# A change to a kernel

A Trainium2 kernel in Tile. Each change is traced through the code before it is run; then its result is given, and at the end why.

## The inputs

From the reference program:

~~~python
D_MODEL = 1024
BATCH = 1
SEQ = 1024
DEPTH = 2
N_A_LAYERS = DEPTH // 2
N_B_LAYERS = DEPTH - N_A_LAYERS
GDN_HEADS = 8
GDN_DK = 128
GDN_DV = 128
GDN_KDIM = GDN_HEADS * GDN_DK
GDN_VDIM = GDN_HEADS * GDN_DV
QKV_DIM = 2 * GDN_KDIM + GDN_VDIM
GDN_PROJ_DIM = QKV_DIM + GDN_VDIM + 2 * GDN_HEADS
CONV_WIDTH = 4
CHUNK = 64
SB_HEADS = 8
SB_DH = D_MODEL // SB_HEADS
SB_DIM = SB_HEADS * SB_DH
Q_BLOCK = 128
D_FF = -(-8 * D_MODEL // (3 * 256)) * 256
EPS = 1e-6
kernel_name = "yoco_gated_deltanet_stick_breaking"
_drawn_inputs = setup_inputs
def setup_inputs(seed: int = 0) -> dict:
    key = jax.random.key(seed)
    ks = jax.random.split(key, 17)
    f32 = jnp.float32
    def dense(k, shape, fan_in, scale=1.0):
        return jax.random.normal(k, shape, f32) * (scale * fan_in ** -0.5)
    def gain(k, shape):
        return 1.0 + 0.02 * jax.random.normal(k, shape, f32)
    out_scale = (2 * DEPTH) ** -0.5
    x = jax.random.normal(ks[0], (BATCH, SEQ, D_MODEL), f32)
    attn_norm = gain(ks[1], (DEPTH, D_MODEL))
    ffn_norm = gain(ks[2], (DEPTH, D_MODEL))
    gdn_w_in = dense(ks[3], (N_A_LAYERS, D_MODEL, GDN_PROJ_DIM), D_MODEL)
    gdn_conv_w = jax.random.normal(ks[4], (N_A_LAYERS, CONV_WIDTH, QKV_DIM), f32) * CONV_WIDTH ** -0.5
    gdn_a_log = jnp.log(jax.random.uniform(ks[5], (N_A_LAYERS, GDN_HEADS), f32, 1.0, 16.0))
    dt = jnp.exp(jax.random.uniform(ks[6], (N_A_LAYERS, GDN_HEADS), f32,
                                    math.log(1e-3), math.log(1e-1)))
    gdn_dt_bias = dt + jnp.log(-jnp.expm1(-dt))
    gdn_o_gain = gain(ks[7], (N_A_LAYERS, GDN_DV))
    gdn_w_out = dense(ks[8], (N_A_LAYERS, GDN_VDIM, D_MODEL), GDN_VDIM, out_scale)
    kv_norm = gain(ks[9], (D_MODEL,))
    w_kv = dense(ks[10], (D_MODEL, 2 * SB_DIM), D_MODEL)
    k_gain = gain(ks[11], (SB_DH,))
    sb_w_q = dense(ks[12], (N_B_LAYERS, D_MODEL, SB_DIM), D_MODEL)
    sb_q_gain = gain(ks[13], (N_B_LAYERS, SB_DH))
    sb_w_out = dense(ks[14], (N_B_LAYERS, SB_DIM, D_MODEL), SB_DIM, out_scale)
    ffn_w_gu = dense(ks[15], (DEPTH, D_MODEL, 2 * D_FF), D_MODEL)
    ffn_w_down = dense(ks[16], (DEPTH, D_FF, D_MODEL), D_FF, out_scale)
    return {"x": x, "attn_norm": attn_norm, "ffn_norm": ffn_norm,
            "gdn_w_in": gdn_w_in, "gdn_conv_w": gdn_conv_w, "gdn_a_log": gdn_a_log,
            "gdn_dt_bias": gdn_dt_bias, "gdn_o_gain": gdn_o_gain, "gdn_w_out": gdn_w_out,
            "kv_norm": kv_norm, "w_kv": w_kv, "k_gain": k_gain,
            "sb_w_q": sb_w_q, "sb_q_gain": sb_q_gain, "sb_w_out": sb_w_out,
            "ffn_w_gu": ffn_w_gu, "ffn_w_down": ffn_w_down}
def setup_inputs(seed=0):
    import zlib
    import numpy as np
    out = dict(_drawn_inputs(seed))
    spreads = {}
    factors = {'attn_norm': 5.203,
     'ffn_norm': 4.965,
     'gdn_o_gain': 8.0,
     'kv_norm': 23.269,
     'k_gain': 22.451,
     'sb_q_gain': 22.782}
    for name, (base, spread) in spreads.items():
        noise = np.random.default_rng([zlib.crc32(name.encode()), seed]).standard_normal(out[name].shape)
        drawn = base * np.exp(spread * noise) if base else spread * noise
        out[name] = __import__('jax').numpy.asarray(drawn.astype(out[name].dtype))
    for name, factor in factors.items():
        out[name] = (out[name] * factor).astype(out[name].dtype)
    return out
~~~

## The kernel

This version passes the check below. Parts that the changes do not touch are left out, as marked.

~~~python
# ... lines 1 to 4 stand in the diff
from concourse.masks import make_identity
from concourse._compat import with_exitstack
F32 = mybir.dt.float32
F32R = mybir.dt.float32r
U8 = mybir.dt.uint8
AF = mybir.ActivationFunctionType
ALU = mybir.AluOpType
AX = mybir.AxisListType
PSUM = bass.MemoryType.PSUM
DRAM = bass.MemoryType.DRAM
P = 128
# ... lines 16 to 38 left out
):
    nc = tc.nc
    act, dve, pool, pe, sp = nc.scalar, nc.vector, nc.gpsimd, nc.tensor, nc.sync
    x2, out2 = x[0], out[0]
    S, D = x2.shape
    NT = S // P
    KT = D // P
    H = gdn_a_log.shape[1]
    CW = gdn_conv_w.shape[1]
    NU = gdn_conv_w.shape[2] // P
    FF = ffn_w_down.shape[1]
    NF = FF // P
    HB = S // 2
    NTH = NT // 2
    DK = P
    def pool_(name, bufs=1, space=None):
# ... lines 55 to 57 left out
    main = pool_("main")
    pu = pool_("pu", 3, PSUM)
    pi = pool_("pi", 5, PSUM)
    dpool = pool_("dpool", 1, DRAM)
    def u_tile():
        return pu.tile([P, HB], F32, tag="u", name="ups")
    def i_tile(shape=(P, 4, P)):
        return pi.tile(list(shape), F32, tag="i", name="ips")
    def n_tile(shape=(P, S)):
        return main.tile(list(shape), F32, tag="n", name="n", bufs=4)
    def x_tile(dt=F32R):
        return main.tile([P, HB], dt, tag="x", name="x", bufs=4 * KT)
# ... lines 70 to 79 left out
    def split(raw, tag, bufs, shape=None, where=None):
        shape = list(raw.shape) if shape is None else shape
        where = main if where is None else where
        hi = where.tile(shape, F32R, tag=tag, name=tag + "h", bufs=bufs)
        lo = where.tile(shape, F32R, tag=tag, name=tag + "l", bufs=bufs)
        act.copy(hi, raw)
        dve.tensor_tensor(lo, raw, hi, op=ALU.subtract)
        return hi, lo
    def raw_tile(shape):
        return main.tile(shape, F32, tag="raw", name="raw", bufs=3)
    def col_raw(w2, c0):
        raw = raw_tile([P, KT, P])
        sp.dma_start(raw, w2[:, c0 : c0 + P].rearrange("(kt p) c -> p kt c", p=P))
        return raw
    def col_unit(w2, c0, gain=None):
        raw = col_raw(w2, c0)
# ... lines 96 to 101 left out
        raw = raw_tile([P, D])
        sp.dma_start(raw, w2[r * P : (r + 1) * P, :])
        return split(raw, tag, bufs, where=where)
# ... lines 105 to 110 left out
        for kt in range(KT):
# ... lines 112 to 125 left out
        def __init__(self, units, load, ahead=2):
# ... lines 127 to 135 left out
    def run(gen):
        for _ in gen:
            pass
# ... lines 139 to 157 left out
    class Norm:
        def __init__(self, gain, odd_act=True):
            self.gain, self.odd_act, self.xT, self.hn, self.todo = gain, odd_act, [], [], []
        def tile(self, ht):
            n = n_tile()
            ss = main.tile([P, 1], F32, tag="nss", name="nss", bufs=4)
            act.activation(n, ht, AF.Square, scale=float(D) ** -0.5, accum_out=ss)
            (pool if self.odd_act else dve).tensor_scalar(ss, ss, EPS, None, op0=ALU.add)
            power = pool.tensor_tensor(ss, ss, mhalf[:, 0:1], op=ALU.pow)
            if self.odd_act and len(self.hn) % 2:
                act.activation(n, ht, AF.Copy, scale=ss)
            else:
                self.behind = (power, dve.tensor_scalar(n, ht, ss, None, op0=ALU.mult))
            self.hn.append(n)
        def half(self, n=KT):
            if not self.todo:
                self.xT.append([])
                self.todo, self.hn = [(self.hn, kt) for kt in range(KT)], []
            for hn, kt in self.todo[:n]:
                ps = i_tile()
                for j in range(NTH):
                    pe.transpose(ps[:, j, :], hn[j][:, kt * P : (kt + 1) * P], ident)
                xh, xl = x_tile(), x_tile()
                psf = ps.rearrange("p a b -> p (a b)")
                if self.gain is None:
                    act.copy(xh, psf)
                    dve.tensor_tensor(xl, psf, xh, op=ALU.subtract)
                else:
                    g = self.gain[:, kt : kt + 1]
                    act.activation(xh, psf, AF.Copy, scale=g)
                    dve.scalar_tensor_tensor(xl, psf, g, xh, op0=ALU.mult, op1=ALU.subtract)
                self.xT[-1].append((xh, xl))
            self.todo = self.todo[n:]
        def row(self, t, nh, ht):
            if nh == 1:
                self.tile(ht)
            k = (MIXER_ROWS if self.gain is not None else FFN_ROWS).get(2 * t + nh, 0)
            if k:
                self.half(k)
# ... lines 197 to 212 left out
    def out_load(oT, hd, n=S):
        raw = raw_tile([P, S])
        sp.dma_start(raw[:, :n], oT[hd][:, :n])
        return raw
    def out_hid(oT, heads, raws=None, last=None):
# ... lines 218 to 220 left out
        for hf in range(2):
            for parts, raw in zip(hid, raws):
                src = raw[:, hf * HB : (hf + 1) * HB]
                if last is not None and hf == 1 and parts is hid[-1]:
                    src = last
# ... lines 226 to 230 left out
    def out_rows(w2, heads, hp=None):
# ... lines 232 to 240 left out
    def add_into(acc):
        fresh = not acc
        def put(t, nh, ps):
            if fresh:
                if nh == 0:
                    acc.append([])
                acc[t].append(x_tile(F32))
                act.copy(acc[t][nh], ps)
            else:
                dve.tensor_tensor(acc[t][nh], acc[t][nh], ps, op=ALU.add)
        return put
    def add_rows(acc, src):
        def put(t, nh, ps):
            add(t, nh, ps)
            if nh == 0:
                rows[0] = n_tile()
                sp.dma_start(rows[0][:, :D], src[t * P : (t + 1) * P, :])
            pool.tensor_tensor(acc[t][nh], acc[t][nh], rows[0][:, nh * HB : (nh + 1) * HB], op=ALU.add)
        add, rows = add_into(acc), [None]
        return put
    def final_put(acc, h, done):
        def put(t, nh, ps):
            hs = h[t][:, nh * HB : (nh + 1) * HB]
            dve.tensor_tensor(hs, hs if acc is None else acc[t][nh], ps, op=ALU.add)
            done(t, nh, h[t])
        return put
    NW = 10
# ... lines 268 to 273 left out
                self.t[t] = self.hp.tile([P, D], F32, tag="W", name="h", bufs=NW)
            return self.t[t]
    def keep_rows(norm, dst):
        def done(t, nh, ht):
            if nh == 1:
                sp.dma_start(dst[t * P : (t + 1) * P, :], ht)
            norm.row(t, nh, ht)
        return done
    def parts_of(src, hi, lo):
        act.copy(hi, src)
        dve.tensor_tensor(lo, src, hi, op=ALU.subtract)
        return hi, lo
    class PairNorm(Norm):
        def __init__(self, gain, hp):
            super().__init__(gain)
            self.hp = hp
            self.X = {n: [None] * 4 for n in ("11", "21", "T1", "T2", "T3", "T4", "22")}
            self.raw, self.nhalf = {}, 0
        def x2(self, dt=F32R):
            return self.hp.tile([P, HB], dt, tag="x2", name="x2", bufs=NX2)
        def columns(self, hn, kt):
            ps = i_tile()
            for j in range(NTH):
                pe.transpose(ps[:, j, :], hn[j][:, kt * P : (kt + 1) * P], ident)
            return ps.rearrange("p a b -> p (a b)")
        def parts(self, name, j, src, tile_=None):
# ... lines 300 to 353 stand in the diff
             4: it.c21, 3: it.c12}[p](ps)
    def triple(ps, a, b, start, stop):
        (ah, al), (bh, bl) = a, b
        pe.matmul(ps, ah, bh, start=start, stop=False, skip_group_check=True)
        pe.matmul(ps, ah, bl, start=False, stop=False, skip_group_check=True)
        pe.matmul(ps, al, bh, start=False, stop=stop, skip_group_check=True)
    def ffn(norm, rows, w_gu, w_down, hp, done, after=None, sizes=(1, 2, 2, 2, 2, 2)):
        X = norm.X
        NPAIR = NF // 2
        def W(dt=F32):
            return hp.tile([P, 2, 4, P], dt, tag="W", name="w", bufs=NW)
        def mw(dt=F32R):
            return main.tile([P, 2, 4, P], dt, tag="w", name="w", bufs=4)
        def ev():
# ... lines 368 to 374 stand in the diff
                self.i, self.w, self.sg = i, {}, None
            def load_u(self):
                self.u = col_raw(w_gu, FF + self.i * P).rearrange("p (a b) c -> p a b c", a=2)
            def load_g(self):
# ... lines 379 to 411 stand in the diff
            def c11(self, ps):
                self.sg = n_tile()
                s = self.sg[:, 0:HB]
                dve.tensor_tensor(s, self.t1, ps, op=ALU.add)
                act.activation(s, s, AF.Silu)
            def u2(self, ps):
                self.t2 = ev()
                act.copy(self.t2, ps)
            def p5(self, ps):
                pass
            def u3(self, ps, c):
                self.t3 = ev()
                act.copy(self.t3, ps)
                dve.tensor_tensor(self.t3, self.t3, c, op=ALU.add)
            def c21(self, ps):
                s = self.sg[:, 0:HB]
                dve.tensor_tensor(s, s, ps, op=ALU.mult)
                hid[self.i] = self.sg[:, :S].rearrange("p (c b x) -> p c b x", b=2, x=P)
            def c12(self, ps):
                s = self.sg[:, HB:S]
                dve.tensor_tensor(s, self.t2, ps, op=ALU.add)
                act.activation(s, s, AF.Silu)
# ... lines 434 to 451 stand in the diff
            s = W()
# ... lines 453 to 480 stand in the diff
            gs.append(list(range(q0, q0 + n)))
            q0 += n
        NB_ = 4 * len(gs)
        h = Rows(hp)
        wd = [{} for _ in gs]
        tiles, hA, hB = {}, {}, {}
# ... lines 487 to 493 stand in the diff
            def __init__(self, gi, q):
                self.gi, self.q, self.w = gi, q, {}
                wd[gi][q] = self.w
            def load(self):
                self.r = [raw_tile([P, 2, HB]) for _ in range(2)]
                for k in range(2):
                    r0 = (2 * self.q + k) * P
                    sp.dma_start(self.r[k].rearrange("p a b -> p (a b)"), w_down[r0 : r0 + P, :])
            def sums(self):
                r = self.r
                self.src = {11: r[0][:, 0], 12: r[0][:, 1], 21: r[1][:, 0], 22: r[1][:, 1]}
                if self.gi == 0:
                    return
                t, s = (W().rearrange("p a b c -> p a (b c)") for _ in range(2))
                pool.tensor_tensor(t[:, 0], r[0][:, 1], r[0][:, 0], op=ALU.subtract)
                pool.tensor_tensor(t[:, 1], r[1][:, 1], t[:, 0], op=ALU.subtract)
                pool.tensor_tensor(s[:, 0], r[1][:, 1], r[0][:, 1], op=ALU.subtract)
                pool.tensor_tensor(s[:, 1], r[1][:, 0], t[:, 1], op=ALU.subtract)
                self.src = {1: r[0][:, 0], 2: r[1][:, 0], 3: r[1][:, 1], 5: t[:, 0], 6: t[:, 1], 7: s[:, 0],
                            4: s[:, 1]}
            def split(self, *ps):
                for p in ps:
                    self.w[p] = parts_of(self.src[p], wd_tile(self.gi), wd_tile(self.gi))
        rights = {(gi, k): Right(gi, q) for gi, g in enumerate(gs) for k, q in enumerate(g)}
        def right(gi, k, what, *a):
            r = rights.get((gi, k))
            if r is not None:
                getattr(r, what)(*a)
        def hid_load(b):
            if b >= NB_:
                return
            gi, c = divmod(b, 4)
            g = gs[gi]
            if gi == 0:
                hA[b] = [mw().rearrange("p a b x -> p (a b) x")]
# ... lines 529 to 550 stand in the diff
        class Block:
            KA = {1: 0, 2: 1, 5: 2, 6: 3}
            KB = {7: 0, 4: 1, 3: 2}
            def __init__(self, b):
                self.b = b
                self.gi, self.c = divmod(b, 4)
            def plain(self, p):
                odd, nh = p // 10 - 1, p % 10 - 1
                ps = u_tile() if odd == nh else i_tile((P, HB))
                t, w = hA[self.b][0], wd[0][gs[0][0]]
# ... lines 561 to 567 stand in the diff
                    if p in self.KA:
# ... lines 569 to 583 stand in the diff
            def finish(self, odd, nh):
                if self.gi == len(gs) - 1:
                    finish(2 * self.c + odd, nh)
            def e1(self, ps):
                self.into(ps, 0, 0)
            def c11(self, ps):
# ... lines 590 to 600 stand in the diff
                self.finish(1, 0)
            def c12(self, ps):
                self.into(ps, 0, 1)
                self.finish(0, 1)
        got = {}
        def finish(t, nh):
            got[t] = got.get(t, 0) + 1
            if after is None:
                done(t, nh, h[t])
            elif got[t] == 2:
                done(t, 1, h[t])
                after.tile(h[t])
        units = [Unit(i) for i in range(NF)]
        blocks = [Block(b) for b in range(NB_)]
        items = units + blocks
        pend = []
# ... lines 617 to 793 stand in the diff
    with tc.tile_pool(name="gdn", bufs=1) as gp:
        HALVES = {"et": 3, "kd": 3, "tmp": 3, "sz": 3, "tm": 1, "ot": 1}
        def half(tag):
            return gp.tile([P, 4, P], F32, tag=tag, name=tag, bufs=HALVES.get(tag, 2))
        def y_tile():
            return gp.tile([P, S], F32, tag="y", name="y", bufs=7)
        xs = [y_tile() for _ in range(NT)]
        def load_x(t):
            sp.dma_start(xs[t], x2[t * P : (t + 1) * P, :])
        load_x(0)
        NR1 = CW * NU
        vec1, vec2 = (half("gb")[:, 0, :] for _ in range(2))
        sp.dma_start(vec1[0:NR1], gdn_conv_w[0].rearrange("w (u p) -> (w u) p", p=P))
        rows2 = []
        for src in (attn_norm, ffn_norm, kv_norm, gdn_o_gain, k_gain, sb_q_gain):
            ap = src if len(src.shape) == 1 else src.rearrange("a b -> (a b)")
            rows2.append(ap.rearrange("(r p) -> r p", p=P))
        offs, r0 = [], 0
        for i, ap in enumerate(rows2):
            if i % 2 == 0:
                load_x(1 + i // 2)
            sp.dma_start(vec2[r0 : r0 + ap.shape[0]], ap)
# ... lines 816 to 829 left out
        units = [(hd, n) for hd in range(H) for n in "kvqz"]
# ... lines 831 to 841 left out
        g_ffn = [gain_cols(1, j, KT) for j in range(2)]
        g_kv = gain_cols(2, 0, KT)
        g_k = gain_cols(4, 0, 1)
        norm = Norm(g_attn[0], False)
        xT = norm.xT
        for t in range(NTH):
            norm.tile(xs[t])
# ... lines 849 to 858 left out
        k0 = split(raw0, "w", 4)
        la = Lookahead(units[1:], lambda u: col_unit(wi, (first[u[1]] + u[0]) * P), 1)
        for t in range(NTH, NT):
            norm.tile(xs[t])
# ... lines 863 to 873 left out
        BB = 16
# ... lines 875 to 920 left out
        def small(tag, bufs=4):
# ... lines 922 to 1105 left out
        pend, last_og = [], [None]
# ... lines 1107 to 1111 left out
            og = main.tile([P, 4, P], F32, tag="og", name="og")
# ... lines 1113 to 1133 left out
        act.activation(sp2, sp2, AF.Exp, scale=-1.0)
# ... lines 1135 to 1167 left out
        groups = [(0, 1), (2, 3), (4, 5), (6, 7)]
        acc = []
        def filler():
            yield from unit_steps(len(units) - 1)
            w2 = gdn_w_out[0]
            ws = out_rows(w2, groups[0][:1])
            raws = [out_load(oT0, hd) for hd in groups[0]]
            yield from unit_steps(1)
            hid = out_hid(oT0, groups[0], raws)
            ws += out_rows(w2, groups[0][1:])
            for i in range(3):
                steps = down_steps(hid, ws, add_rows(acc, x2) if i == 2 else add_into(acc))
                if i < 2:
                    out, steps = with_next(steps, out_hid, oT0, groups[i + 1])
                yield from steps
                if i < 2:
                    hid, ws = out[0], out_rows(w2, groups[i + 1])
        fill = filler()
# ... lines 1186 to 1188 left out
        for k, it in enumerate(items):
            streams = [(scan_steps(*it), SCAN), (part(fill, 2 * UNIT), 2 * UNIT)]
            if k + 1 < len(items):
                streams.append((next_steps(k + 1), PREP))
            else:
                streams.append((late(), 4 * UNIT))
# ... lines 1195 to 1218 stand in the diff
        tc.keep_in_program_order(act.preload_act_table_set("natural_log_exp_and_others"))
        def sb_tile(tag, nm):
            return ap_.tile([P, S], F32R, tag=tag, name=nm, bufs=4 if tag != "v" else 3)
        posts, clock = [], [0]
        POST, SCALE, BACK = 3000, 2000, 3000
        def post(delay, fn, *args):
            posts.append((clock[0] + delay, fn, args))
            posts.sort(key=lambda p: p[0])
        def with_posts(gen):
            for cost in gen:
                clock[0] += cost
                yield cost
                while posts and posts[0][0] <= clock[0]:
                    _, fn, args = posts.pop(0)
                    yield fn(*args)
        def flush():
            while posts:
                _, fn, args = posts.pop(0)
# ... lines 1237 to 1243 left out
            sq = main.tile([P, 4, P], F32, tag="og", name="sq")
# ... lines 1245 to 1252 left out
        def q_take(hd):
            hi, lo = sb_tile("q", "qh"), sb_tile("q", "ql")
            ss = ap_.tile([P, NT], F32, tag="ssq", name="ssq", bufs=2)
            f = f_tile(hd)
            def norm(hf):
# ... lines 1258 to 1266 left out
        def k_take(hd):
            f = f_tile(hd)
            hi, lo = sb_tile("k", "kh"), sb_tile("k", "kl")
            qkv[hd, "k"] = (hi, lo)
            def norm(hf):
# ... lines 1272 to 1276 left out
            def scale(hf, tps, ss):
# ... lines 1278 to 1394 left out
        src = {"q": (sb_w_q[0], 0, g_attn[1]), "k": (w_kv, 0, g_kv), "v": (w_kv, H, g_kv)}
        units = [(hd, n) for hd in range(H) for n in "kqv"]
# ... lines 1397 to 1399 left out
        def head_all(hd):
# ... lines 1401 to 1404 left out
            for take in takes:
                last = hd == H - 1 and take is takes[-1]
# ... lines 1407 to 1411 left out
        groups = [(0, 1), (2, 3), (4, 5), (6, 7)]
        acc = []
        def tail():
            g0, g1 = groups[:2]
            w2 = sb_w_out[0]
# ... lines 1417 to 1419 left out
            hid = out_hid(oT1, g0, raws)
            ws += out_rows(w2, g0[1:])
            yield 0
            ws1 = []
            def with_rows(steps):
                for i, cost in enumerate(steps):
                    yield cost
                    if i == 4:
                        ws1.extend(row_unit(w2, hd, tag, 4, ap_) for hd, tag in zip(g1, "kq"))
            out, steps = with_next(down_steps(hid, ws, add_into(acc)), out_hid, oT1, g1)
            yield from with_rows(steps)
            yield from down_steps(out[0], ws1, add_rows(acc, hsp))
        fill = tail()
        run(qkv_steps(0))
        flush()
        for hd in range(H):
            if hd + 1 < H:
                merge((sb_steps(hd), ATT), (qkv_steps(hd + 1), QKV))
            else:
                flush()
                merge((sb_steps(hd), ATT), (part(fill, 3 * UNIT), 3 * UNIT))
# ... lines 1441 to 1450 stand in the diff
def kernel(**inputs):
    import numpy as _np
    import concourse.bacc as _bacc
    import concourse.tile as _tile
    from concourse import mybir as _mybir
    from concourse.bass_utils import run_bass_kernel_spmd as _run
    nc = _bacc.Bacc("TRN2", target_bir_lowering=False, num_devices=1)
    arrays, args = {}, []
    for name in _INS:
        a = _np.ascontiguousarray(inputs[name])
        arrays[f"in_{name}_dram"] = a
        args.append(nc.dram_tensor(f"in_{name}_dram", a.shape, _mybir.dt.from_np(a.dtype), kind="ExternalInput").ap())
    for i, (shape, dtype) in enumerate(_OUTS):
        dt = _mybir.dt.from_np(_np.dtype(dtype))
        args.append(nc.dram_tensor(f"out_{i}_dram", shape, dt, kind="ExternalOutput").ap())
# ... lines 1466 to 1468 left out
    got = tuple(r.results[0][f"out_{i}_dram"] for i in range(len(_OUTS)))
    return got[0]
~~~

## The check

Each version is built for the chip and then run in the instruction-level simulator with its race detector on. The run must end, and the outputs must be finite and agree with the reference within bounds. A version can fail by a data race, a semaphore race, a deadlock, NaN or inf, wrong values, a read of memory that it has not written, or a refusal by the build. The simulator fills memory that was never written with NaN and refuses most reads of bytes that still belong to an earlier tile. Tile gives a tile its slot at its first write; tiles of one tag take their slots in the order in which the code first writes them, while other ready work may be reordered; a deadlock over slots is found when the kernel is built.

## Change 1, to the kernel above

~~~diff
--- before.py
+++ after.py
@@ -1,4 +1,5 @@
 from contextlib import ExitStack
+from itertools import chain
 import concourse.bass as bass
 import concourse.tile as tile
 from concourse import mybir
@@ -300,54 +301,50 @@
             tile_ = x_tile if tile_ is None else tile_
             self.X[name][j] = parts_of(src, tile_(), tile_())
         def half(self, n=KT):
-            g = lambda kt: self.gain[:, kt : kt + 1]
-            if self.nhalf == 0:
-                if not self.todo:
-                    self.todo, self.hn = [(self.hn, kt) for kt in range(KT)], []
-                for hn, kt in self.todo[:n]:
-                    r = self.x2(F32)
-                    act.activation(r, self.columns(hn, kt), AF.Copy, scale=g(kt))
-                    self.raw[kt] = r
-                    self.parts(("11", "21")[kt // 4], kt % 4, r, self.x2)
-                self.todo = self.todo[n:]
-                if not self.todo:
-                    self.nhalf = 1
-                return
-            hn, self.hn = self.hn, []
-            rr = [self.hp.tile([P, 2, HB], F32, tag="W", name="r2", bufs=NW) for _ in range(4)]
-            tt = []
-            for j in range(4):
-                r = rr[j]
-                act.activation(r[:, 0], self.columns(hn, j), AF.Copy, scale=g(j))
-                t1, t2 = x_tile(F32), x_tile(F32)
-                pool.tensor_tensor(t1, r[:, 0], self.raw[j], op=ALU.subtract)
-                act.activation(r[:, 1], self.columns(hn, 4 + j), AF.Copy, scale=g(4 + j))
-                dve.tensor_tensor(t2, r[:, 1], t1, op=ALU.subtract)
-                tt.append((t1, t2))
-            for j in range(4):
-                self.parts("T2", j, tt[j][1])
-            for j in range(4):
-                pool.tensor_tensor(rr[j][:, 0], rr[j][:, 1], rr[j][:, 0], op=ALU.subtract)
-                self.parts("T1", j, tt[j][0])
-            for j in range(4):
-                self.parts("T3", j, rr[j][:, 0])
-                pool.tensor_tensor(rr[j][:, 0], self.raw[4 + j], tt[j][1], op=ALU.subtract)
-            for j in range(4):
-                self.parts("22", j, rr[j][:, 1], self.x2)
-            for j in range(4):
-                self.parts("T4", j, rr[j][:, 0])
+            if not self.todo:
+                self.todo, self.hn = [(self.hn, kt) for kt in range(KT)], []
+            for hn, kt in self.todo[:n]:
+                r = self.x2(F32)
+                act.activation(r, self.columns(hn, kt), AF.Copy, scale=self.gain[:, kt : kt + 1])
+                self.raw[kt] = r
+                self.parts(("11", "21")[kt // 4], kt % 4, r, self.x2)
+            self.todo = self.todo[n:]
+        def second_ready(self):
+            return len(self.raw) == KT and len(self.hn) == NTH
+        def second(self, j):
+            rr = [x_tile(F32), x_tile(F32)]
+            t1 = x_tile(F32)
+            t2 = x_tile(F32) if j else main.tile([P, HB], F32, tag="og", name="t2")
+            for k, r in enumerate(rr):
+                kt = 4 * k + j
+                act.activation(r, self.columns(self.hn, kt), AF.Copy, scale=self.gain[:, kt : kt + 1])
+            dve.tensor_tensor(t1, rr[0], self.raw[j], op=ALU.subtract)
+            dve.tensor_tensor(t2, rr[1], t1, op=ALU.subtract)
+            self.parts("T2", j, t2)
+            self.tt = getattr(self, "tt", []) + [(*rr, t1, t2)]
+        def side5(self, j):
+            self.parts("T1", j, self.tt[j][2])
+        def side347(self, j):
+            r12, r22, _, t2 = self.tt[j]
+            dve.tensor_tensor(r12, r22, r12, op=ALU.subtract)
+            self.parts("T3", j, r12)
+            dve.tensor_tensor(t2, self.raw[4 + j], t2, op=ALU.subtract)
+            self.parts("22", j, r22, self.x2)
+        def side4(self, j):
+            self.parts("T4", j, self.tt[j][3])
     class Seven:
-        ORDER = (1, -3, -4, 6, 2, 5, 7)
         def __init__(self, items):
             self.items, self.bank = items, {}
-        def step(self, i, p, out=True):
+        def step(self, *a):
+            run(self.steps(*a))
+        def steps(self, i, p, out=True):
             it = self.items(i)
             key, start = {1: ("B", True), 6: ("B", False), 7: ("B", False), 4: ("B", False),
                           2: ("A", True), 5: ("C", True), 3: ("C", False)}[p]
             if start:
                 self.bank[i, key] = i_tile((P, HB)) if key == "B" else u_tile()
             ps = self.bank[i, key]
-            it.products(p, ps, start, p in (2, 3, 4))
+            yield from it.products(p, ps, start, p in (2, 3, 4))
             if p == 2 and not out:
                 return
             {1: it.e1, 2: it.c11, 6: it.u2, 5: it.p5, 7: lambda q: it.u3(q, self.bank[i, "C"]),
@@ -368,7 +365,7 @@
             return hp.tile([P, HB], F32, tag="ev", name="ev", bufs=4)
         hid = {}
         hsa = [dpool.tile([4, P, 8, P], F32, name="hsa") for _ in range(NPAIR)]
-        hsb = [dpool.tile([4, P, 3, P], F32, name="hsb") for _ in range(NPAIR)]
+        hsb = [dpool.tile([4, P, 6, P], F32, name="hsb") for _ in range(NPAIR)]
         class Unit:
             XN = {1: "11", 2: "21", 3: "22", 4: "T4", 5: "T1", 6: "T2", 7: "T3"}
             def __init__(self, i):
@@ -379,33 +376,30 @@
                 self.g = col_raw(w_gu, self.i * P).rearrange("p (a b) c -> p a b c", a=2)
             def sum12(self):
                 self.s = W()
-                pool.tensor_tensor(self.s[:, 0], self.u[:, 0], self.u[:, 1], op=ALU.add)
-                pool.tensor_tensor(self.s[:, 1], self.s[:, 0], self.g[:, 0], op=ALU.subtract)
+                dve.tensor_tensor(self.s[:, 0], self.u[:, 0], self.u[:, 1], op=ALU.add)
+                dve.tensor_tensor(self.s[:, 1], self.s[:, 0], self.g[:, 0], op=ALU.subtract)
             def sum34(self):
                 self.r = W()
-                pool.tensor_tensor(self.r[:, 0], self.g[:, 0], self.u[:, 0], op=ALU.subtract)
-                pool.tensor_tensor(self.r[:, 1], self.g[:, 1], self.s[:, 1], op=ALU.subtract)
+                dve.tensor_tensor(self.r[:, 0], self.g[:, 0], self.u[:, 0], op=ALU.subtract)
+                dve.tensor_tensor(self.r[:, 1], self.g[:, 1], self.s[:, 1], op=ALU.subtract)
             def both(self, a, b, src, tile_):
                 hi, lo = parts_of(src, tile_(F32R), tile_(F32R))
                 self.w[a], self.w[b] = (hi[:, 0], lo[:, 0]), (hi[:, 1], lo[:, 1])
-            def one(self, a, src):
-                t = W(F32R)
-                self.w[a] = parts_of(src, t[:, 0], t[:, 1])
             def split12(self):
                 self.both(5, 6, self.s, W)
             def split_g(self):
                 self.both(1, 2, self.g, mw)
-            def split3(self):
-                self.one(7, self.r[:, 0])
-            def split4(self):
-                self.one(3, self.r[:, 1])
+            def split34(self):
+                self.both(7, 3, self.r, W)
             def split22(self):
-                self.one(4, self.u[:, 1])
+                t = W(F32R)
+                self.w[4] = parts_of(self.u[:, 1], t[:, 0], t[:, 1])
             def products(self, p, ps, start, stop):
                 wh, wl = self.w[p]
                 x = X[self.XN[p]]
                 for j in range(4):
                     triple(ps, (wh[:, j], wl[:, j]), x[j], start and j == 0, stop and j == 3)
+                    yield
             def e1(self, ps):
                 self.t1 = ev()
                 act.copy(self.t1, ps)
@@ -434,18 +428,21 @@
                 pool.tensor_tensor(s, s, self.t3, op=ALU.mult)
         def put(dst, k, src):
             sp.dma_start(dst[:, :, k, :].rearrange("c p x -> p c x"), src)
+        def split_put(dst, k0, k1, *srcs):
+            hi = mw()
+            for k, v in enumerate(srcs):
+                act.copy(hi[:, k], v)
+                dve.tensor_tensor(v, v, hi[:, k], op=ALU.subtract)
+            yield
+            for k, v in enumerate(srcs):
+                put(dst, k0 + k, hi[:, k].bitcast(F32))
+                put(dst, k1 + k, v)
         def sums0():
             v = [hid.pop(k) for k in range(2)]
+            yield
+            yield
             for b in range(2):
-                hi = mw()
-                for k in range(2):
-                    s = v[k][:, :, b]
-                    act.copy(hi[:, k], s)
-                    dve.tensor_tensor(s, s, hi[:, k], op=ALU.subtract)
-                yield
-                for k in range(2):
-                    put(hsa[0], 2 * b + k, hi[:, k].bitcast(F32))
-                    put(hsa[0], 4 + 2 * b + k, v[k][:, :, b])
+                yield from split_put(hsa[0], 2 * b, 4 + 2 * b, *(t[:, :, b] for t in v))
                 yield
         def sums(q):
             v = [hid.pop(2 * q + k) for k in range(2)]
@@ -453,28 +450,24 @@
             pool.tensor_tensor(s[:, 0], v[0][:, :, 1], v[1][:, :, 1], op=ALU.add)
             pool.tensor_tensor(s[:, 1], s[:, 0], v[0][:, :, 0], op=ALU.subtract)
             yield
-            r = W()
-            pool.tensor_tensor(r[:, 0], v[0][:, :, 0], v[0][:, :, 1], op=ALU.subtract)
-            pool.tensor_tensor(r[:, 1], v[1][:, :, 0], s[:, 1], op=ALU.subtract)
-            put(hsb[q], 1, v[1][:, :, 1])
+            v3, v4 = v[0][:, :, 1], main.tile([P, 4, P], F32, tag="og", name="s4")
+            pool.tensor_tensor(v3, v[0][:, :, 0], v3, op=ALU.subtract)
+            pool.tensor_tensor(v4, v[1][:, :, 0], s[:, 1], op=ALU.subtract)
             yield
             hi = mw()
             act.copy(hi, s)
             dve.tensor_tensor(s, s, hi, op=ALU.subtract)
-            put(hsb[q], 0, r[:, 0])
-            put(hsb[q], 2, r[:, 1])
             yield
-            h2 = mw()
-            for k in range(2):
-                act.copy(h2[:, k], v[k][:, :, 0])
-                dve.tensor_tensor(v[k][:, :, 0], v[k][:, :, 0], h2[:, k], op=ALU.subtract)
+            yield
             for k in range(2):
                 put(hsa[q], 2 + k, hi[:, k].bitcast(F32))
                 put(hsa[q], 6 + k, s[:, k])
+            yield from split_put(hsa[q], 0, 4, *(t[:, :, 0] for t in v))
             yield
-            for k in range(2):
-                put(hsa[q], k, h2[:, k].bitcast(F32))
-                put(hsa[q], 4 + k, v[k][:, :, 0])
+            yield
+            yield from split_put(hsb[q], 0, 3, v3, v[1][:, :, 1])
+            yield
+            yield from split_put(hsb[q], 2, 5, v4)
             yield
         gs, q0 = [], 0
         for n in sizes:
@@ -487,7 +480,7 @@
         def wd_tile(gi):
             n = tiles.get(gi, 0)
             tiles[gi] = n + 1
-            if gi == 0 or ((n >= 20) if gi % 2 == 0 else not 16 <= n < 20):
+            if gi == 0 or n >= 20 or gi % 2 and 8 <= n < 16:
                 return hp.tile([P, HB], F32R, tag="x2", name="wd", bufs=NX2)
             return x_tile()
         class Right:
@@ -529,22 +522,18 @@
                 sp.dma_start(hA[b][0].bitcast(F32), hsa[0][c])
                 return
             hA[b] = [mw().rearrange("p a b x -> p (a b) x") for _ in g]
+            hB[b] = []
             for t, q in zip(hA[b], g):
                 sp.dma_start(t.bitcast(F32), hsa[q][c])
-            raw = (raw_tile([P, 2, 4, P]) if gi == len(gs) - 1 and after is not None else n_tile((P, 2, 4, P)))
-            hB[b] = raw[:, : len(g), :3]
-            for k, q in enumerate(g):
-                sp.dma_start(hB[b][:, k], hsb[q][c])
-        def hid_split(b):
-            if b not in hB:
-                return
-            raw, out = hB[b], []
-            n = raw.shape[1]
-            for m, e in ((0, 2), (2, 1)):
-                hi, lo = parts_of(raw[:, :, m : m + e],
-                                  *(x_tile().rearrange("p (a b c) -> p a b c", a=2, b=2)[:, :n, :e] for _ in range(2)))
-                out += [(hi[:, :, k], lo[:, :, k]) for k in range(e)]
-            hB[b] = out
+                if gi == len(gs) - 1 and after is not None:
+                    parts = [x_tile().rearrange("p (a x) -> p a x", x=P)[:, :3] for _ in range(2)]
+                    for k, t in enumerate(parts):
+                        sp.dma_start(t.bitcast(F32), hsb[q][c][:, 3 * k : 3 * k + 3])
+                else:
+                    t = main.tile([P, 2, 4, P], F32R, tag="n", name="hb", bufs=4).rearrange("p a b x -> p (a b) x")
+                    sp.dma_start(t[:, :6].bitcast(F32), hsb[q][c])
+                    parts = t[:, :3], t[:, 3:6]
+                hB[b].append(parts)
         def rows_load(c):
             for t in (2 * c, 2 * c + 1):
                 sp.dma_start(h[t], rows[t * P : (t + 1) * P, :])
@@ -561,7 +550,7 @@
                 for k in range(2):
                     m = 2 * odd + k
                     triple(ps, (t[:, m], t[:, 4 + m]), w[10 * (k + 1) + nh + 1], k == 0, k == 1)
-                (self.via if p == 21 else self.into)(ps, odd, nh)
+                self.into(ps, odd, nh)
             def products(self, p, ps, start, stop):
                 g = gs[self.gi]
                 for k, q in enumerate(g):
@@ -569,15 +558,11 @@
                         t, m = hA[self.b][k], self.KA[p]
                         left = t[:, m], t[:, 4 + m]
                     else:
-                        left = tuple(v[:, k] for v in hB[self.b][self.KB[p]])
+                        left = tuple(t[:, self.KB[p]] for t in hB[self.b][k])
                     triple(ps, left, wd[self.gi][q][p], start and k == 0, stop and k == len(g) - 1)
+                    yield
             def half(self, odd, nh):
                 return h[2 * self.c + odd][:, nh * HB : (nh + 1) * HB]
-            def via(self, ps, odd, nh):
-                e = ev()
-                act.copy(e, ps)
-                d = self.half(odd, nh)
-                pool.tensor_tensor(d, d, e, op=ALU.add)
             def into(self, ps, odd, nh):
                 d = self.half(odd, nh)
                 dve.tensor_tensor(d, d, ps, op=ALU.add)
@@ -590,11 +575,11 @@
                 self.into(ps, 0, 0)
                 self.finish(0, 0)
             def u2(self, ps):
-                self.via(ps, 0, 1)
+                self.into(ps, 0, 1)
             def p5(self, ps):
                 self.into(ps, 1, 1)
             def u3(self, ps, c):
-                self.via(ps, 1, 1)
+                self.into(ps, 1, 1)
                 self.finish(1, 1)
             def c21(self, ps):
                 self.into(ps, 1, 0)
@@ -617,177 +602,164 @@
         def beside_unit(i, s):
             u = units[i]
             j = units[i + 1] if i + 1 < NF else None
-            if s == 0:
+            if s == 0 and i > 2:
+                u.split12()
+            elif s == 1:
+                u.split34()
+            elif s == 2:
                 if j:
                     j.sum12()
-                else:
-                    right(0, 0, "sums")
-                if i > 1:
-                    u.split3()
-            elif s == 1:
-                if i > 1:
-                    u.split4()
-            elif s == 2:
+            elif s == 3:
+                if i % 2 == 0:
+                    pend.append(sums(i // 2 - 1) if i > 2 else sums0())
+            elif s == 4:
+                if j:
+                    j.split_g()
+            elif s == 5:
+                if j:
+                    j.sum34()
+            elif s == 6:
                 if j:
                     j.split22()
-            elif s == 3:
-                if j:
-                    j.sum34()
-                    if i + 2 < NF:
-                        units[i + 2].load_u()
-                if i % 2 == 0 and i >= 2:
-                    pend.append(sums(i // 2 - 1) if i > 2 else sums0())
-            elif s == 5:
-                if j:
-                    j.split_g()
-            elif s == 6:
-                if j:
-                    j.split12()
                     if i + 2 < NF:
                         units[i + 2].load_g()
-            if pend and s >= 3:
+                        units[i + 2].load_u()
+            if pend:
                 next(pend[0], None)
             if i == NF - 2 and s == 6:
                 right(0, 0, "load")
             if i == NF - 1:
-                if s == 1:
-                    right(0, 0, "split", 11, 21)
+                if s == 0:
+                    right(0, 0, "sums")
+                    right(0, 0, "split", 11, 12)
                 elif s == 2:
-                    right(0, 0, "split", 12, 22)
+                    right(0, 0, "split", 21, 22)
                     right(1, 0, "load")
                 elif s == 4:
                     hid_load(0)
                     rows_load(0)
+                    right(1, 0, "sums")
                 elif s == 5:
-                    right(1, 0, "sums")
+                    right(1, 0, "split", 1, 2)
                 elif s == 6:
-                    right(1, 0, "split", 1, 6)
+                    right(1, 0, "split", 6, 5)
+        SIDES = (1, 2, 6, 5, 7, 3, 4)
         def beside_block(b, s):
             gi, c = divmod(b, 4)
             if gi == 0:
-                if b == 0 and s == 2:
+                k = 6 + 4 * (c - 1) + s if c else s
+                if k == 2:
                     pend.append(sums(NPAIR - 1))
                 if s == 0:
-                    hid_load(b + 1)
                     if c < 3:
                         rows_load(c + 1)
-                if b == 0 and s == 1:
-                    right(1, 0, "split", 2, 5)
-                elif b == 0 and s == 3:
+                    hid_load(b + 1)
+                if k == 0:
                     right(1, 0, "split", 7)
-                elif b == 0 and s == 5:
+                elif k == 1:
                     right(1, 0, "split", 3, 4)
                     right(1, 1, "load")
-                elif c == 1 and s == 1:
+                elif k == 3:
                     right(1, 1, "sums")
-                elif c == 2 and s == 0:
-                    right(1, 1, "split", 1)
-                elif c == 2 and s == 3:
-                    right(1, 1, "split", 6)
-                elif c == 3 and s == 1:
-                    right(1, 1, "split", 2)
-                elif c == 3 and s == 3:
-                    hid_split(4)
+                elif k in (5, 7, 9, 11, 13, 15, 16):
+                    right(1, 1, "split", SIDES[(5, 7, 9, 11, 13, 15, 16).index(k)])
             else:
-                if c == 0:
-                    if s == 0:
-                        right(gi, 1, "split", 5, 7)
-                    elif s == 2:
-                        right(gi, 1, "split", 3, 4)
-                    elif s == 3:
-                        right(gi + 1, 0, "load")
-                elif c == 1:
-                    if s == 0:
-                        right(gi + 1, 0, "sums")
-                    elif s == 1:
-                        right(gi + 1, 0, "split", 1, 6)
-                    elif s == 3:
-                        right(gi + 1, 0, "split", 2, 5)
-                    elif s == 5:
-                        right(gi + 1, 0, "split", 7)
-                elif c == 2:
-                    if s == 0:
-                        right(gi + 1, 0, "split", 3, 4)
-                    elif s == 1:
-                        right(gi + 1, 1, "load")
-                    elif s == 4:
-                        right(gi + 1, 1, "sums")
-                elif c == 3:
-                    if s == 0:
-                        right(gi + 1, 1, "split", 1, 6)
-                    elif s == 2:
-                        right(gi + 1, 1, "split", 2)
+                k = 7 * c + s
                 if s == 1:
                     hid_load(b + 1)
-                elif s == 5:
-                    hid_split(b + 1)
+                if k == 1:
+                    right(gi + 1, 0, "load")
+                elif k == 4:
+                    right(gi + 1, 0, "sums")
+                elif 6 <= k < 13:
+                    right(gi + 1, 0, "split", SIDES[k - 6])
+                elif k == 13:
+                    right(gi + 1, 1, "load")
+                elif k == 15:
+                    right(gi + 1, 1, "sums")
+                elif 18 <= k < 25:
+                    right(gi + 1, 1, "split", SIDES[k - 18])
             if pend:
                 next(pend[0], None)
             if after is not None and (after.todo or len(after.hn) == NTH and not after.xT):
                 after.half(1)
         run_ = Seven(lambda i: items[i])
-        units[0].load_u()
-        units[0].load_g()
-        units[0].sum12()
-        units[0].split_g()
-        units[1].load_u()
-        units[0].sum34()
-        units[0].split12()
-        units[0].split22()
-        units[0].split3()
-        units[0].split4()
+        u0, u1, u2 = units[:3]
+        for work in ([u0.load_u, u0.load_g], [u1.load_u], [], [], [u0.sum12], [u0.split12], [u0.sum34], [u0.split_g],
+                     [u1.load_g], [], [], [u1.split_g]):
+            for f in work:
+                f()
+            yield
+        while not norm.second_ready():
+            yield
         run_.step(0, 1)
         run_.step(0, 2, False)
-        units[1].load_g()
-        units[1].split22()
-        units[1].split_g()
-        run_.step(1, 1)
-        run_.step(1, 2, False)
-        norm.half()
-        for i in range(2):
-            units[i].c11(run_.bank[i, "A"])
-        units[1].sum12()
+        u1.sum12()
+        u1.split12()
+        u1.sum34()
+        u2.load_g()
+        both = chain(run_.steps(1, 1), run_.steps(1, 2, False))
+        for j in range(4):
+            norm.second(j)
+            for _ in range(2):
+                next(both, None)
+        run(both)
+        u2.split_g()
         run_.step(0, 6)
-        units[1].sum34()
-        units[2].load_u()
+        for j in range(4):
+            norm.side5(j)
+        run_.step(1, 6)
+        for u, k in ((u0, 0), (u1, 1)):
+            u.c11(run_.bank[k, "A"])
+        u0.split34()
+        run_.step(2, 1)
         run_.step(0, 5)
-        units[1].split12()
+        u1.split34()
+        for j in range(4):
+            norm.side347(j)
+        run_.step(1, 5)
+        run_.step(2, 2)
+        u0.split22()
+        u2.load_u()
         run_.step(0, 7)
-        units[1].split3()
-        run_.step(1, 6)
-        units[2].load_g()
+        u1.split22()
+        units[3].load_u()
+        run_.step(1, 7)
+        for j in range(4):
+            norm.side4(j)
+        u2.sum12()
         run_.step(0, 3)
-        units[1].split4()
-        units[2].sum12()
+        u2.split12()
+        run_.step(1, 3)
+        u2.sum34()
+        units[3].load_g()
         run_.step(0, 4)
-        units[2].split22()
-        run_.step(1, 5)
-        units[2].split_g()
-        units[2].sum34()
-        run_.step(1, 7)
-        units[2].split12()
-        units[3].load_u()
-        units[3].load_g()
+        u2.split22()
+        run_.step(1, 4)
         for i in range(2, len(items)):
-            if i < NF:
-                order_ = Seven.ORDER
-            elif i < NF + 4:
-                order_ = (11, *((-3, -4) if i == NF else ()), 21, 12, 22)
+            b = i - NF
+            if i == 2:
+                order_ = ((1, 0), (2, 6), (3, 0), (4, 5), (5, 0), (6, 7))
+            elif b < 0:
+                order_ = tuple(enumerate((1, -4, -3, 6, 2, 5, 7)))
+            elif b < 4:
+                order_ = tuple(enumerate((11, *((-4, -3) if b == 0 else ()), 21, 12, 22)))
+            elif b == 4:
+                order_ = ((0, 1), (1, 0), (2, 5), (3, 6), (4, 2), (5, 0), (6, 7))
             else:
-                order_ = Seven.ORDER if i > NF + 4 else (1, 6, 2, 5, 7)
-            for s, p in enumerate(order_):
+                order_ = tuple(enumerate((1, -3, -4, 6, 5, 2, 7)))
+            for s, p in order_:
                 if p > 10:
                     items[i].plain(p)
-                else:
+                elif p:
                     run_.step(*((i, p) if p > 0 else (i - 1, -p)))
-                if i < NF:
+                if b < 0:
                     beside_unit(i, s)
                 else:
-                    for s_ in ((0, 1), (2,), (3, 4), (5,), (6,))[s] if len(order_) == 5 else (s,):
-                        beside_block(i - NF, s_)
-            if pend and next(pend[0], 1) is not None:
+                    beside_block(b, s)
+            if pend and (b >= 0 or i % 2) and next(pend[0], 1) is not None:
                 pend.pop(0)
-        for p in (3, 4):
+        for p in (4, 3):
             run_.step(len(items) - 1, p)
     oT0 = dpool.tile([H, P, S], F32, name="oT0")
     gcd = dpool.tile([H, S], F32, name="gcd")
@@ -1195,24 +1167,25 @@
             merge(*streams)
         run(part(fill, 4500))
         gated_out()
-    def mixer_tail(groups, oT, w2, acc, hp, done, before=(), last=None):
+    def mixer_tail(groups, oT, w2, acc, hp, done, side, before=(), last=None):
         h = Rows(hp)
         for g in groups:
             final = g is groups[-1]
             hid, ws = out_hid(oT, g, None, last if final else None), out_rows(w2, g, hp)
             run(before)
             before = down_steps(hid, ws, final_put(acc, h, done) if final else add_into(acc))
-        run(before)
+        for _ in before:
+            next(side, None)
     hsp = dpool.tile([S, D], F32, name="hsp")
     hmid = dpool.tile([S, D], F32, name="hmid")
     with tc.tile_pool(name="ffn0", bufs=1) as hp:
-        norm = PairNorm(g_ffn[0], hp)
-        mixer_tail(groups[3:], oT0, gdn_w_out[0], acc, hp, keep_rows(norm, hmid), fill, last_og[0])
-        norm1 = Norm(None)
+        norm, norm1 = PairNorm(g_ffn[0], hp), Norm(None)
         def spill(t, nh, ht):
             if nh == 1:
                 sp.dma_start(hsp[t * P : (t + 1) * P, :], ht)
-        ffn(norm, hmid, ffn_w_gu[0], ffn_w_down[0], hp, spill, norm1)
+        steps = ffn(norm, hmid, ffn_w_gu[0], ffn_w_down[0], hp, spill, norm1)
+        mixer_tail(groups[3:], oT0, gdn_w_out[0], acc, hp, keep_rows(norm, hmid), steps, fill, last_og[0])
+        run(steps)
         xT = norm1.xT
     oT1 = dpool.tile([H, P, S], F32, name="oT1")
     with tc.tile_pool(name="sba", bufs=1) as ap_:
@@ -1441,10 +1414,11 @@
     hmid1 = dpool.tile([S, D], F32, name="hmid1")
     with tc.tile_pool(name="ffn1", bufs=1) as hp:
         norm = PairNorm(g_ffn[1], hp)
-        mixer_tail(groups[2:], oT1, sb_w_out[0], acc, hp, keep_rows(norm, hmid1), fill)
-        ffn(norm, hmid1, ffn_w_gu[1], ffn_w_down[1], hp,
-            lambda t, nh, ht: sp.dma_start(out2[t * P : (t + 1) * P, nh * HB : (nh + 1) * HB],
-                                           ht[:, nh * HB : (nh + 1) * HB]))
+        steps = ffn(norm, hmid1, ffn_w_gu[1], ffn_w_down[1], hp,
+                    lambda t, nh, ht: sp.dma_start(out2[t * P : (t + 1) * P, nh * HB : (nh + 1) * HB],
+                                                   ht[:, nh * HB : (nh + 1) * HB]))
+        mixer_tail(groups[2:], oT1, sb_w_out[0], acc, hp, keep_rows(norm, hmid1), steps, fill)
+        run(steps)
 _INS = ['x', 'attn_norm', 'ffn_norm', 'gdn_w_in', 'gdn_conv_w', 'gdn_a_log', 'gdn_dt_bias', 'gdn_o_gain',
         'gdn_w_out', 'kv_norm', 'w_kv', 'k_gain', 'sb_w_q', 'sb_q_gain', 'sb_w_out', 'ffn_w_gu', 'ffn_w_down']
 _OUTS = [((1, 1024, 1024), 'float32')]
~~~

### Trace

**Step 1. The hunks in order.**
- Import of `chain`.
- `PairNorm.half` keeps only the first half. `second`, `side5`, `side347` and `side4` take over the second half, with scratch now in tags "x" and "og" instead of "W".
- `Seven.step` wraps a generator `steps`, and `products` yields.
- `hsb` grows from 3 to 6 planes, already split into high and low parts. `sums` and `sums0` are rewritten through `split_put`.
- `Unit` sums move from `pool` to `dve`, and `split3`/`split4` merge into `split34`.
- `wd_tile` changes its choice between "x2" and "x".
- `hid_load` reads the split `hsb`, and `hid_split` goes.
- `via` goes, so `into` adds from PSUM directly.
- The schedules `beside_unit`, `beside_block` and the prologue of `ffn` are rewritten. `ffn` becomes a generator.
- `mixer_tail` steps that generator, and both call sites change.

**Step 2. Is the generator wired correctly?** `ffn` now contains `yield`, so a call returns a generator. `mixer_tail` advances it with `next(side, None)`, and `run(steps)` finishes it. If `second_ready` were never true, `while not norm.second_ready(): yield` would spin for ever under `run`. `len(self.raw) == KT` needs eight `half` trips. `half` then leaves `self.hn` as the list that `tile` appends to, because `self.hn` was reset to `[]` when `todo` was filled. Four more tiles bring it to `NTH` = 4. The `row` call that drives this goes by `FFN_ROWS` or `MIXER_ROWS`, which are left out, so the exact row is not visible.

**Step 3. PSUM slots in the prologue.** Tag "u" has 3 slots and "i" has 5. Steps (0,1), (0,2), (1,1), (1,2) hold B0, B1 in "i" and A0, A1 in "u". `second` uses the other three "i" slots one column at a time. `c11` on both units reads A0 and A1, after which `run_.step(2, 1)` takes B2, and (0,5), (1,5), (2,2) take C0, C1, A2 in "u". That is 3 of 5 and 3 of 3. The accumulation groups of a unit that are open together lie in different banks. In `chain(run_.steps(1, 1), ...)` the matmuls interleave only with transposes into other "i" tiles. No fault here.

**Step 4. Operands of the new arithmetic.** `dve.tensor_tensor(d, d, ps, op=ALU.add)` has one PSUM input, as the Trainium skill's PSUM page demands of VectorE. `side347` works in place: `r12 = r22 - r12` and `t2 = raw - t2`, whole tiles with the same access pattern on input and output. Algebra of `second`: t1 = r12 − r11, t2 = r22 − t1, T3 = r22 − r12, T4 = r21 − t2. That matches the removed code, which used the same four expressions.

**Step 5. How many "x" slots does the second half need?** `x_tile` is `main.tile([P, HB], ..., tag="x", bufs=4 * KT)`, with KT = 1024 // 128 = 8, so 32 slots. `parts` with no `tile_` takes two `x_tile`s, and "T1", "T2", "T3", "T4" each take 4 × 2 = 8, so the finished parts fill 32 exactly. The parts named "11", "21" and "22" go to "x2". Every scratch tile in "x" therefore has to be gone before the last part is written.

`second(j)` takes rr (2), t1 (1), t2, and the T2 pair (2). The line is `t2 = x_tile(F32) if j else main.tile([P, HB], F32, tag="og", name="t2")`: for j = 0 t2 lies in "og", for j = 1, 2, 3 in "x".
- j = 0: 5 tiles, total 5.
- j = 1: 6, total 11.
- j = 2: 17.
- j = 3: 23.

The earlier `acc` tiles of this tag are last read by `final_put`, before `hn` is complete, so they release.

**Step 6. `side5` and `side347`.** `side5` adds two tiles per trip and lets go of t1 after each: 23 + 8 − 4 = 27, with a peak below 32. `side347(0)` adds two for T3, giving 29; r12 is then last read by the T3 `parts`, and r22 by the "22" `parts`, so 27 again. The middle trips repeat this, and j = 3 ends at 27. The content is T2 8, T1 8, T3 8, and t2 of j = 1, 2, 3.

**Step 7. `side4`, run in the order `for j in range(4): norm.side4(j)`.**
- j = 0: T4 pair, 27 + 2 = 29. Its source is the "og" tile, so no "x" slot is released.
- j = 1: 31, then t2 of j = 1 is released: 30.
- j = 2: 32, then release: 31.
- j = 3: `hi` takes slot 32. `lo` needs a thirty-third.

Can t2 of j = 3 release before `lo`? `parts_of` is `act.copy(hi, src)` followed by `dve.tensor_tensor(lo, src, hi, op=ALU.subtract)`. The instruction that first writes `lo` also reads `src`, which is that t2. Its slot is freed only after the instruction which waits for a slot.

**Step 8. Could any other of the 31 release first?** T2 is read by `p == 6`, T1 by 5, T3 by 7, for every unit up to NF − 1 = 21. The T4 pairs are read by `p == 4`. The first product 4 is `run_.step(0, 4)`, written after `side4`, and needs `x[3]` of T4, the missing `lo`. The products of unit 2 onward that read T1, T2 and T3 are written later, and units 3 to 21 still have to read them. So no part tile can reach its last reader before this `lo` exists. Reordering other ready work does not help, since tiles of one tag are first written in code order and the later T1/T2/T3 readers include products of units whose evacuations and PSUM banks stand behind product 4 of units 0 and 1: with "B" of units 0, 1, 2 held until their product 4, two "i" slots and no path to unit 21 remain.

The old code put the T4 source in `rr`, tag "W", so its last pair had no source in "x". Here the one tile placed outside "x" belongs to the trip that runs first, not the last.

**Step 9. Remaining places, briefly.** `hsb` planes: `split_put(hsb[q], 0, 3, v3, v22)` writes 0, 1 and 3, 4; `split_put(hsb[q], 2, 5, v4)` writes 2 and 5. `KB = {7: 0, 4: 1, 3: 2}` with `parts = t[:, :3], t[:, 3:6]` reads the same planes. "og" for `s4` is taken long after t2 of j = 0. `hid_load` on the last group reads `3 * k : 3 * k + 3`, within 6. These agree.

**Step 10. Weighing.** The slot cycle in `side4(3)` does not depend on data or timing: 32 slots, 30 finished parts, one source and one `hi` held, and `lo` waiting on its own source. It is met in the first `ffn`, when the kernel is built. The forecast is a deadlock over tag "x" slots found by the build.

Verdict before the run: it deadlocks (chance of passing: 4 in 100).

### Result

The version deadlocked.

~~~text
DeadlockException: Deadlock detected!
Tile x_8066 (needed by I-8068, InstTensorTensor from kernel.py::285) is waiting for a slot of tag 'x' (without tag= or offset=, a tile's tag is its name) of pool 'main' (bufs=32); all of that tag's slots are held by x_7756, x_7757, x_7785, x_7786, x_7813, x_7814, x_7829, x_7844, x_7845, x_7872, x_7873, x_7876, x_7877, x_7880, x_7881, x_7884, x_7885, x_7945, x_7946, x_7955, x_7956, x_7965, x_7966, x_7975, x_7976, x_8053, x_8054, x_8057, x_8058, x_8061, x_8062, x_8065.
Tile raw_8478 (needed by I-8479, InstDMACopy from kernel.py::93) is waiting for a slot of tag 'raw' (without tag= or offset=, a tile's tag is its name) of pool 'main' (bufs=3); all of that tag's slots are held by raw_8204, raw_8343, raw_8345.
If the tiles on a line above must be live at the same time, raise bufs= for their tag or give some of them another tag.
  line 1440, in kernel: with _tile.TileContext(nc) as tc:
~~~

## Trying a fix

Step 7 holds: x_8065 is `hi` of the last T4 pair and x_8066 its `lo`, needed by I-8068, whose source is `t2` of `j` = 3. `raw_8478` is likely secondary. A repair must put the last trip's source, not the first's, in "og".

~~~diff
--- before.py
+++ after.py
@@ -315,5 +315,5 @@
             rr = [x_tile(F32), x_tile(F32)]
             t1 = x_tile(F32)
-            t2 = x_tile(F32) if j else main.tile([P, HB], F32, tag="og", name="t2")
+            t2 = x_tile(F32) if j < 3 else main.tile([P, HB], F32, tag="og", name="t2")
             for k, r in enumerate(rr):
                 kt = 4 * k + j
~~~

`second` now totals 6, 12, 18 and 23 slots; `side5` and `side347` still end at 27. `side4` peaks at 29, 30 and 31, releasing one `t2` each time, so 30 remain and the last pair fills 32 exactly. The "og" tile lives from `second(3)` to `side4(3)`, before any `s4`. The remaining risk is a later slot or value fault in the rewritten schedules, which this build never reached; a pass is likelier than not. Chance of passing: 80 in 100.

The patched version gave wrong values.

~~~text
output 0 (1, 1024, 1024): relative error 4.020e-01 (under 2e-2 is asked for); farthest at (0, 772, 947): 18.715972900390625 for -64.68508911132812
~~~

### A second try, on top of the first

The first fault is gone: the build ended and the kernel ran. Another one that it hid now shows: wrong values, farthest at row 772, which lies in row tile 6 (768 to 895). In the first `ffn`, `finish` calls `after.tile` when a row tile's second half ends, and `Norm.tile` appends to `hn`; `Norm.half` takes `hn[j]` as column block `j`, so completion order is token order. Even tiles end in `c12`, product 3; odd tiles in `c21`, product 4. The block loop keeps 3 before 4, but the changed last loop, `for p in (4, 3)`, ends tile 7 before tile 6. `norm1` then holds those 128-token blocks swapped, while `hsp` keeps the right order. A repair must end product 3 first there. Units may run 4 first, since `hid` is keyed by unit.

~~~diff
--- before.py
+++ after.py
@@ -760,5 +760,5 @@
             if pend and (b >= 0 or i % 2) and next(pend[0], 1) is not None:
                 pend.pop(0)
-        for p in (4, 3):
+        for p in (3, 4):
             run_.step(len(items) - 1, p)
     oT0 = dpool.tile([H, P, S], F32, name="oT0")
~~~

The last block now ends `c12` before `c21`, so tile 6 enters `norm1.hn` before tile 7, as in every earlier block of that group. Both products only read finished operands, and their banks "C" and "B" differ, so no slot count changes. The second `ffn` has no `after` and is indifferent to the order. The planes, sums and splits recount correctly, so a further value fault is possible but unlikely. Chance of passing: 93 in 100.

The patched version passed the check.

The last run confirms that the first patch ended the deadlock and that product 3 before product 4 in the last loop gives right values; it was not run on a chip. Both patches cure their faults. Given up is the change's 4-before-3 order in the closing loop alone, also in the second `ffn`, which passes no `after` and did not need it. No run tested the second patch without the first.

## Why change 1 failed

Two rules decide the case. A tile of tag "x" holds one of `bufs=4 * KT` = 32 slots until its last reader has run, so an instruction that waits for a slot cannot free the slot of its own source. Before the change T4's source lay in `rr`, tag "W", outside that tag.

The second rule is one of order: `Norm.tile` appends to `hn`, and `half` takes `hn[j]` by position, so row tiles must finish in token order. Before the change the closing loop, `for p in (3, 4)`, kept it.

On a chip. The build stops while the instructions are being ordered, so no program exists and nothing reaches a chip.

The trace in hindsight. The forecast of a deadlock was right. Steps 5 to 8 decided it: their slot counts recompute against the code, and the first run's message agrees with them.

One clause of step 1 is too wide: of the second half's scratch only `rr` lay in tag "W" before the change, while the removed line `t1, t2 = x_tile(F32), x_tile(F32)` already used tag "x". The slot counts do not rest on that clause.

Step 2 rested on the left-out `FFN_ROWS` and `MIXER_ROWS`. Its doubt is settled: the message names tiles that `side4` takes after the loop on `second_ready`, and the patched version, which leaves that loop unchanged, passed.

One fault was missed. Step 1 mentions the rewritten schedules of `ffn`, but no step follows `for p in (4, 3)` into `finish` and `after.tile`. The deadlock hid it, and the first try's run showed it as wrong values.

To carry over. When scratch tiles move into a tag whose slots the results fill exactly, count the slots trip by trip, and check that the source of the last result lies outside that tag, since the instruction that first writes the last tile also reads that source. When a change reorders products, also check every list that is filled in completion order and read by position.
